# A change to a kernel

A Trainium2 kernel in raw Bass. Each change is traced through the code before it is run; then its result is given, and at the end why.

## The inputs

From the reference program:

~~~python
D_MODEL = 1024
BATCH = 1
SEQ = 128
DEPTH = 4
DEC_BATCH = 1
DEC_SEQ = 128
PAST_LEN = 128
GRID_W = 64
N_MIXERS = 4
N_HYENA = (DEPTH + 3) // 4
N_GLA = (DEPTH + 2) // 4
N_FNET = (DEPTH + 1) // 4
N_POOL = DEPTH // 4
HY_ORDER = 2
HY_BANDS = 8
HY_EMB = 1 + 2 * HY_BANDS
HY_FILTER_HIDDEN = 64
HY_FAST_DECAY = 0.3
HY_SLOW_DECAY = 1.5
HY_DECAY_TARGET = 1e-2
GLA_HEADS = 4
GLA_DK = D_MODEL // 2 // GLA_HEADS
GLA_DV = D_MODEL // GLA_HEADS
GLA_GATE_RANK = 16
GLA_GATE_NORMALIZER = 16.0
GLA_CHUNK = 64
FNET_GROUPS = 4
POOL_WINDOWS = (2, 4, 8, 16)
POOL_GROUP = D_MODEL // len(POOL_WINDOWS)
MOE_GROUPS = 4
MOE_PER_GROUP = 4
MOE_EXPERTS = MOE_GROUPS * MOE_PER_GROUP
MOE_HIDDEN = D_MODEL // 2
NORM_EPS = 1e-6
kernel_name = 'hybrid_diffusion_trunk_step'
~~~

The reference program's inputs, by name, type and shape:

~~~text
x_prompt: float32 [1, 128, 1024]
x_sample: float32 [1, 128, 1024]
state_gla: float32 [1, 1, 2, 4, 128, 256]
c: float32 [1, 1024]
c_ctx: float32 [1024]
w_ada: float32 [4, 1024, 6144]
b_ada: float32 [4, 6144]
norm_g: float32 [4, 2, 1024]
hy_w_in: float32 [1, 1024, 3072]
hy_b_in: float32 [1, 3072]
hy_conv_w: float32 [1, 3, 3072]
hy_conv_b: float32 [1, 3072]
hy_f_w1: float32 [1, 17, 64]
hy_f_b1: float32 [1, 64]
hy_f_freq: float32 [1, 64]
hy_f_w2: float32 [1, 64, 64]
hy_f_b2: float32 [1, 64]
hy_f_w3: float32 [1, 64, 4096]
hy_skip: float32 [1, 2, 1024]
hy_w_out: float32 [1, 1024, 1024]
hy_b_out: float32 [1, 1024]
gla_w_q: float32 [1, 1024, 512]
gla_w_k: float32 [1, 1024, 512]
gla_w_v: float32 [1, 1024, 1024]
gla_w_g: float32 [1, 1024, 1024]
gla_w_gk1: float32 [1, 2, 1024, 16]
gla_w_gk2: float32 [1, 2, 16, 512]
gla_b_gk: float32 [1, 2, 512]
gla_norm_g: float32 [1, 256]
gla_w_o: float32 [1, 1024, 1024]
fn_w_out: float32 [1, 1024, 1024]
fn_b_out: float32 [1, 1024]
pool_w: float32 [1, 4, 256, 256]
pool_b: float32 [1, 1024]
pool_scale: float32 [1, 1024]
moe_w_rg: float32 [4, 1024, 4]
moe_w_re: float32 [4, 1024, 16]
moe_w1: float32 [4, 16, 1024, 512]
moe_w3: float32 [4, 16, 1024, 512]
moe_w2: float32 [4, 16, 512, 1024]
final_g: float32 [1024]
~~~

## The kernel

This version passes the check below. Parts that the changes do not touch are left out, as marked.

~~~python
import math
from contextlib import ExitStack
import numpy as np
import concourse.bass as bass
from concourse import mybir
F32 = mybir.dt.float32
BF16 = mybir.dt.bfloat16
I32 = mybir.dt.int32
U8 = mybir.dt.uint8
ALU = mybir.AluOpType
ACT = mybir.ActivationFunctionType
AX = mybir.AxisListType
D = 1024
L = 128
G = 2
NT = G * L
P = 128
KD = D // P
LAYERS = 4
GRID_W = 64
EPS = 1e-6
HY_BANDS, HY_HID, HY_ORDER = 8, 64, 2
# ... lines 23 to 25 left out
EXPERTS, EGROUPS, FF = 16, 4, 512
SLOTS = 64
PAIRS = EXPERTS // 2
RING = 6
# ... lines 30 to 41 left out
def constants():
# ... lines 43 to 62 left out
    dft = np.concatenate([fwd_re, fwd_im, kf_im, kb_re, kb_im, kf_d, kb_d, inv_re, inv_im], axis=1)
    bands = np.linspace(1e-4, HY_BANDS - 1, HY_BANDS)
    a = (2 * np.pi * n / L)[:, None] * bands[None]
    pos = np.concatenate([(n / L)[:, None], np.cos(a), -np.sin(a)], axis=-1).T
    deltas = np.linspace(math.log(1e-2) / 1.5, math.log(1e-2) / 0.3, D)
    window = np.exp(-np.linspace(0, 1, L)[:, None] * np.abs(deltas)[None])
# ... lines 69 to 72 left out
    fnet = np.concatenate([cs, np.cos(tok) / math.sqrt(L * c), -np.sin(tok) / math.sqrt(L * c)], axis=1)
    def mean(length, k):
        m = np.zeros((length, length))
# ... lines 76 to 79 left out
    pool = []
    for g in range(G):
        for k in WINDOWS:
# ... lines 83 to 94 stand in the diff
def piece_stream(layers):
    ada = lambda at: [("ada", n // 3, n % 3, j) for n in ADA_AT[at] if n < 3 * layers for j in range(4)]
    halves = lambda name: [(name, 0), (name, 1)]
    lay = [ada("start") + sum([[("w_in", c), ("w_in", c + 1)] + ada(f"w_in{c + 1}") for c in (0, 2, 4)], [])
# ... lines 99 to 101 left out
           ada("fnet") + halves("fn"),
           [("pool", 0)]]
    used, out, at = [0] * RING, [], 0
    for i in range(layers):
        for what in lay[i]:
            slot = at % RING
# ... lines 108 to 114 left out
def build(nc, a, layers=LAYERS):
# ... lines 116 to 121 left out
    def s(name):
        if name not in sems:
            sems[name] = ctx.enter_context(nc.semaphore(name))
        return sems[name]
    def sb(name, shape, dt=F32):
        return ctx.enter_context(nc.sbuf_tensor(name, shape, dt))
    with ctx:
        ring = [sb(f"ring{i}", [P, PIECE]) for i in range(RING)]
        xT = sb("xT", [P, KD, G, L])
# ... lines 131 to 139 stand in the diff
        scale = sb("scale", [P, LAYERS, 2, KD, G])
        condT = sb("condT", [P, KD, 32])
        rstd = sb("rstd", [P, G, L])
        rows = sb("rows", [P, 512])
        small = sb("small", [P, 4])
        eps, one = small[:, 0:1], small[:, 1:2]
        rw = sb("rw", [P, KD, 20])
        mask = sb("mask", [P, 2, P], U8)
        over = sb("over", [1, 2], I32)
        bank = [ctx.enter_context(nc.psum_tensor(f"bank{i}", [P, 512], F32)) for i in range(8)]
        def ar(lo, *dims):
            n = int(np.prod(dims))
            v = arena[:, lo:lo + n]
            if len(dims) == 1:
                return v
            names = "abcd"[:len(dims)]
            return v.rearrange(f"p ({' '.join(names)}) -> p {' '.join(names)}",
                               **dict(zip(names, dims)))
        def vcol(name, lo, n=1):
            return vec[:, VEC[name] + lo:VEC[name] + lo + n]
# ... lines 160 to 167 left out
        xin = ar(15360, G, D)
        vrows = ar(17408, 4, P)
        w3f = ar(6144, 4096)
        kfb = ar(10240, 2, HY_ORDER, D)
        win = ar(14336, D)
        spec = ar(0, 3, HY_ORDER, D)
        uT = ar(6144, 24, G, L)
        zt = ar(12288, G, D)
        prod = ar(14336, D)
        ysp = ar(15360, 2, D)
# ... lines 178 to 183 stand in the diff
        sil = ar(3072, FF)
        hid = ar(3584, FF)
        hidT = ar(4096, 4, P)
        yv = ar(4608, D)
        sel = ar(5632, G, 2, SLOTS)
# ... lines 189 to 195 stand in the diff
        rt = ar(6800, 1024)
        yb = ar(14336, 4, NT)
        fnp = ar(8192, G, 4, 512)
        fnm = ar(12288, KD, G, L)
        plr = ar(8192, G, 4, 256)
        qT, kT = ar(0, HEADS, G, L), ar(1024, HEADS, G, L)
        vrow = ar(2048, G, D)
        gT = ar(4096, KD, NT)
# ... lines 204 to 231 left out
        r_mx, r_rd = rtv(176, 1), rtv(177, 4)
# ... lines 233 to 263 left out
        def expert_load(sp, kind, e, i, first_expert, full):
            slot = moe_slots[i][2 * kind + e]
            dst = piece(slot, KD, FF) if kind < 2 else piece(slot, 4, D)
            src = expert_dram[kind][bass.ds(first_expert + e, 1)].rearrange("o p k n -> p (o k) n")
            sp.dma_start(dst, src).then_inc(s(f"{full}{slot if full == 'full' else 2 * kind + e}"), 16)
        def needed_rounds(eng, i):
            eng.wait_ge(s("rounds_known"), i + 1)
            return eng.value_load(over[0:1, 0:1], min_val=1, max_val=NT // SLOTS)
# ... lines 272 to 281 left out
        def vector_loads(eng, part):
            for name, t, r, n in vec_layout()[part::2]:
                dst = vrows[r:r + n, t, :]
# ... lines 285 to 287 left out
                elif name in ("hy_f_b1", "hy_f_freq", "hy_f_b2"):
                    src, dst = a[name], vrows[r:r + 1, t, 0:HY_HID]
# ... lines 290 to 297 left out
                eng.dma_start(dst, src).then_inc(s("vrows_loaded"), 16)
        @block.sync
        def _(sp):
# ... lines 301 to 318 left out
            for what, slot, nth in stream:
                if what[0] != "moe":
                    slot_free(slot)
                    src, n = source(what)
                    sp.dma_start(piece(slot, n, 512) if what[0] != "pool" else piece(slot, n, 256), src) \
                        .then_inc(s(f"full{slot}"), 16)
# ... lines 325 to 331 left out
                with sp.Fori(1, PAIRS) as p:
                    for kind in range(3):
                        sem, v = used_up("", kind, 1)
                        sp.wait_ge(sem, (PAIRS * i + p) * v)
                        for e in range(2):
                            expert_load(sp, kind, e, i, EXPERTS * i + p * 2, "full")
                rounds = needed_rounds(sp, i)
                def one_round(b):
                    for kind in range(3):
                        sem, v = used_up("", kind, 1)
                        sp.wait_ge(sem, PAIRS * (i + 1) * v)
# ... lines 343 to 349 left out
                for kind in range(3):
                    for e in range(2):
                        last[moe_slots[i][2 * kind + e]] = (USED[kind], PAIRS * (i + 1) * (2 if kind == 2 else 1))
# ... lines 353 to 356 left out
            if layers > 1:
                sp.wait_ge(s("state_stored"), 32)
# ... lines 359 to 370 stand in the diff
            for w, name in enumerate(("wq", "wk")):
                slot = arrived((name, 0))
                for h in range(HEADS):
                    w8 = piece(slot, KD, 512)
                    for k in range(KD):
                        last = mm(half(4 * w + h), w8[:, k, h * P:h * P + P], hT[:, k].rearrange("p g t -> p (g t)"),
# ... lines 377 to 382 left out
            for h in range(2):
                slot = arrived(("wv", h))
# ... lines 385 to 391 left out
            for m in range(KD):
                if m % 4 == 0:
                    slot = arrived(("wg", m // 4))
# ... lines 395 to 449 left out
            for h in range(HEADS):
                dst = bank[4 + h // 2][:, (h % 2) * NT:(h % 2) * NT + NT]
# ... lines 452 to 466 left out
        def _(pe):
            reg = fb_count(pe, "pe_extra_pairs")
            def arrived(what):
                slot, nth = where[what]
                pe.wait_ge(s(f"full{slot}"), 16 * (nth + 1))
                return slot
            def ada(i, q):
# ... lines 474 to 477 left out
                for k in range(KD):
                    for j in range(4):
                        last = mm(bank[7][32 * j:32 * j + 32, :], condT[:, k, :], piece(slots[j], KD, 512)[:, k, :],
# ... lines 481 to 483 left out
                for t in range(4):
                    last = tr(bank[7][:, t * P:t * P + P], rows[:, t * P:t * P + P], ident)
                last.then_inc(s("ada_tr"), 1)
            def ada_at(point):
# ... lines 488 to 502 stand in the diff
                last.then_inc(s(done), 1)
            def residual(i, name, rhs=None):
                for m in range(KD):
                    if m % 4 == 0:
                        slot = arrived((name, m // 4))
# ... lines 508 to 513 stand in the diff
                    slot = moe_slots[i][n]
                    if pre == "":
                        pe.wait_ge(s(f"full{slot}"), (p + (nbase[n] + 1)) * 16)
# ... lines 517 to 524 left out
                def pair(p, more):
# ... lines 526 to 528 left out
                    for kind, done in ((0, "h1_mm"), (1, "h3_mm")):
# ... lines 530 to 538 left out
                        last.then_inc(s(pre + done), 1)
# ... lines 540 to 573 left out
                for m in range(4):
                    mm(bank[m][:], zeros[:], zeros[:, 0:1].broadcast_to([P, 512]), start=True, stop=False, skip_group_check=True)
                pe.wait_ge(s(pre + "sel_ready"), b + 1)
                gather(None)
                with pe.Fori(0, PAIRS - 1) as p:
# ... lines 579 to 589 stand in the diff
                for g in range(G):
                    for k in range(KD):
                        last = tr(bank[2 * g + k // 4][:, (k % 4) * P:(k % 4) * P + P], hT[:, k, g], ident)
                    if g == 0:
                        last.then_inc(s("htok_tr"), 1)
                        pe.wait_ge(s("logits"), i + 1)
                        for gg in range(G):
                            lt = tr(bank[5][:, gg * 32:gg * 32 + 20], lraw[0:20, gg * P:gg * P + P], ident[0:20, 0:20])
                        lt.then_inc(s("logits_tr"), 1)
# ... lines 599 to 612 stand in the diff
                    moe_round("fb_", b, i)
                further_rounds(pe, i, rounds, reg, one_round)
            pe.wait_ge(s("base_loaded"), 16)
            pe.wait_ge(s("vrows_loaded"), 16 * len(vec_layout()))
            for t in range(4):
                last = tr(bank[4][:, t * P:t * P + P], vrows[:, t, :], ident)
# ... lines 619 to 625 left out
            dft = [cm[:, n * P:n * P + P] for n in range(9)]
            FRE, FIM, KFI, KBR, KBI, KFD, KBD, IRE, IIM = dft
            pe.wait_ge(s("filter_loaded"), 16 * 3)
            mm(bank[5][0:HY_HID, 0:L], fsmall[0:HY_EMB, 1, 0:HY_HID], fsmall[0:HY_EMB, 0, :]).then_inc(s("f_mm"), 1)
            pe.wait_ge(s("f_sin"), 1)
            mm(bank[5][0:HY_HID, 0:L], fsmall[0:HY_HID, 2, 0:HY_HID], fsmall[0:HY_HID, 4, :]).then_inc(s("f_mm"), 1)
# ... lines 632 to 640 left out
            pe.wait_ge(s("x_copied"), 4)
            norm(0)
            def spectra(w):
                mf, mb_ = ((FRE, KBR), (KFI, KBI), (KFD, KBD))[w]
                for o in range(HY_ORDER):
                    for h in range(2):
# ... lines 647 to 649 left out
                        mm(bank[c % 4][:], mf, kfb[:, 0, o, h * 512:h * 512 + 512], start=True, stop=False)
                        mm(bank[c % 4][:], mb_, kfb[:, 1, o, h * 512:h * 512 + 512], start=False, stop=True) \
                            .then_inc(s("spec_mm"), 1)
            for w in range(3):
# ... lines 654 to 668 stand in the diff
            def to_rows(n):
                if n < 2:
                    pe.wait_ge(s("conv_ready"), 8)
                if n:
                    pe.wait_ge(s("zt_ready"), 2 * n)
                if n > 1:
                    pe.wait_ge(s("z_ready"), n - 1)
# ... lines 676 to 678 left out
            def forward(n):
                pe.wait_ge(s("zt_ready"), 2 * n + 2)
                if n:
                    pe.wait_ge(s("prods"), 4 * n)
# ... lines 683 to 686 left out
            def inverse(n):
                pe.wait_ge(s("yspec"), 2 * n + 2)
                pe.wait_ge(s("zt_ready"), min(2 * n + 4, 8))
                if n:
                    pe.wait_ge(s("z_ready"), n)
                for k in range(KD):
                    dst = bank[4 + k // 4][:, (k % 4) * P:(k % 4) * P + P]
# ... lines 694 to 707 left out
            ada_at("conv1")
            forward(3)
            inverse(2)
            ada_at("conv2")
            inverse(3)
            pe.wait_ge(s("z_ready"), 4)
# ... lines 714 to 725 stand in the diff
                    for r in range(4):
                        n = 4 * g + r
# ... lines 728 to 733 stand in the diff
                pe.wait_ge(s("fn_rows"), 8)
                for m in range(KD):
                    for g in range(G):
                        dst = half(m)[:, g * L:g * L + L]
                        rws = fnp[:, g, m // 2]
                        mm(dst, rws[:, (m % 2) * P:(m % 2) * P + P], cl, start=True, stop=False)
                        last = mm(dst, rws[:, 256 + (m % 2) * P:256 + (m % 2) * P + P], sl, start=False, stop=True)
# ... lines 741 to 743 left out
                residual(2, "fn", rhs=fnm)
                moe(2)
# ... lines 746 to 753 stand in the diff
                    for r in range(4):
# ... lines 755 to 760 stand in the diff
                pe.wait_ge(s("pool_rows"), 4)
                for m in range(KD):
                    for g in range(G):
# ... lines 764 to 769 stand in the diff
                pe.wait_ge(s("final_ready"), g + 1)
                for k in range(KD):
                    last = tr(bank[2 * g + k // 4][:, (k % 4) * P:(k % 4) * P + P], hT[:, k, g], ident)
                last.then_inc(s("out_tr"), 1)
        @block.scalar
        def _(act):
            reg = fb_count(act, "act_extra_pairs")
            act_fn = nc.scalar.activation
            chained = [0]
            def chain(ins):
                chained[0] += 1
                ins.then_inc(s("act_chain"), 1)
                act.wait_ge(s("act_chain"), chained[0])
# ... lines 783 to 798 stand in the diff
                    act.wait_ge(s("normed"), KD * n + k + 1)
                    act_fn(hT[:, k, 0], hT[:, k, 0], ACT.Identity, bias=mod[:, i, 24 * w + k, 0:1],
                           scale=scale[:, i, w, k, 0:1]).then_inc(s("h0_ready"), 1)
            def residual(i, bias, src):
                for m in range(KD):
                    act.wait_ge(s("res_mm"), KD * i + m + 1 if i < 3 else KD * i + (m | 1) + 1)
                    if m >= 4:
# ... lines 806 to 811 stand in the diff
                for h in range(2):
                    act_fn(xg[:, 4 * h:4 * h + 4], psum_tok(6 + h, 4), ACT.Copy).then_inc(s(pre + "xg_ready"), 1)
            def moe_round(pre, b):
                def pair(p, more):
                    n = b + p
                    act.wait_ge(s(pre + "h1_mm"), n + 1)
                    act.wait_ge(s(pre + "hid_ready"), n)
                    act_fn(sil[:], bank[4][:], ACT.Silu).then_inc(s(pre + "sil_ready"), 1)
                    if more:
                        evac(pre, n + 1)
                    act.wait_ge(s(pre + "selT_mm"), n + 1)
                    act.wait_ge(s(pre + "scattered"), n)
                    act_fn(selT[:], bank[5][:, 0:NT], ACT.Copy).then_inc(s(pre + "selT_ready"), 1)
                    act.wait_ge(s(pre + "y_mm"), n * 2 + 1)
                    act_fn(yv[:, 0:512], bank[6][:], ACT.Copy).then_inc(s(pre + "yv_lo"), 1)
                evac(pre, b)
                with act.Fori(0, PAIRS - 1) as p:
# ... lines 829 to 835 stand in the diff
                for g in range(G):
                    act.wait_ge(s("htok_tr"), 2 * i + g + 1)
                    for h in range(2):
                        last = act_fn(htok[:, g, h * 512:h * 512 + 512], bank[2 * g + h][:], ACT.Copy)
# ... lines 840 to 847 stand in the diff
                    moe_round("fb_", b)
                    act.wait_ge(s("fb_rounds_added"), b // PAIRS + 1)
                further_rounds(act, i, rounds, reg, one_round)
            act.wait_ge(s("vec_ready"), 1)
            act.wait_ge(s("cond_ready"), 1)
            for g, name in enumerate(("c_ctx", "c")):
                act_fn(condT[:, :, g], vcol(name, 0, KD), ACT.Silu).then_inc(s("cond_ready"), 1)
            for n in range(2):
                act.wait_ge(s("f_arg"), n + 1)
                act_fn(fsmall[0:HY_HID, 4 + n, :], fsmall[0:HY_HID, 3, :], ACT.Sin).then_inc(s("f_sin"), 1)
# ... lines 858 to 866 left out
            for m in range(24):
                act.wait_ge(s("win_mm"), m + 1)
                if m >= 4:
                    act.wait_ge(s("conv_ready"), m - 3)
                act_fn(up[:, m % 4, :, 1:L + 1], bank[m % 4][:, 0:NT].rearrange("p (g t) -> p g t", g=G), ACT.Identity,
                       bias=vcol("hy_b_in", m)).then_inc(s("up_ready"), 1)
            for n in range(4):
                act.wait_ge(s("zt_tr"), n + 1)
                for h in range(2):
                    act_fn(zt[:, n % 2, h * 512:h * 512 + 512], bank[4 + h][:], ACT.Copy).then_inc(s("zt_ready"), 1)
            residual(0, "hy_b_out", quarter)
            moe(0)
            if layers > 1:
                norm(2)
                shift(2)
                for b in range(2):
                    act.wait_ge(s("gla_proj"), b + 1)
                    act_fn(qT[:, 2 * b:2 * b + 2], bank[b][:].rearrange("p (h g t) -> p h g t", h=2, g=G),
                           ACT.Copy, scale=DK ** -0.5).then_inc(s("qk_ready"), 1)
                def gate_logs(d):
# ... lines 887 to 896 left out
                    act_fn(gt[:], gt[:], ACT.Ln, bias=one).then_inc(s("gate_ln"), 1)
                def gate_k(d):
                    act.wait_ge(s("gate_cum"), 2 * d + 1)
                    act_fn(e2[:], gt[:], ACT.Exp, scale=-1.0 / 16).then_inc(s("k_exp"), 1)
                    act.wait_ge(s("gate_cum"), 2 * d + 2)
                    act_fn(gx[:], gx[:], ACT.Exp, scale=1.0 / 16).then_inc(s("k_exp"), 1)
                def gate_q(d):
                    if d:
                        act.wait_ge(s("upd_read"), 3)
                    act_fn(e1[:], gt[:], ACT.Exp, scale=1.0 / 16).then_inc(s("q_exp"), 1)
# ... lines 907 to 917 left out
                for m in range(KD):
                    act.wait_ge(s("gla_proj"), 9 + m)
                    act_fn(gT[:, m], bank[m % 4][:, 0:NT], ACT.Silu).then_inc(s("g_ready"), 1)
                gate_logs(1)
                def k_rows(d):
                    for g in range(G):
                        act.wait_ge(s("kd_tr"), 2 * d + g + 1)
                        act_fn(kdr[:, g], psum_tok(6, 4), ACT.Copy).then_inc(s("kdr_ready"), 1)
# ... lines 926 to 935 left out
                for b in range(2):
                    v = ors[:, 2 * b:2 * b + 2].rearrange("p h t -> p (h t)")
                    chain(act_fn(v, bank[4 + b][:], ACT.Ln, bias=eps, scale=1.0 / DV))
                    act_fn(v, v, ACT.Exp, scale=-0.5).then_inc(s("ors_ready"), 1)
                residual(1, None, quarter)
                moe(1)
            if layers > 2:
                norm(4)
                shift(4)
                for n in range(8):
                    act.wait_ge(s("fn_ch_mm"), n + 1)
                    act_fn(fnp[:, n // 4, n % 4], bank[n % 4][:], ACT.Copy).then_inc(s("fn_rows"), 1)
# ... lines 948 to 964 left out
        def _(dve):
# ... lines 966 to 969 left out
            def chain(ins):
                chained[0] += 1
                ins.then_inc(s("dve_chain"), 1)
                dve.wait_ge(s("dve_chain"), chained[0])
            def ada(i, q):
# ... lines 975 to 979 left out
                dst = mod[:, i, 16 * q:16 * q + 16].rearrange("p (j t) g -> p j t g", j=4)
                bia = b_ada(i, 16 * q, 16).rearrange("p (j t) -> p j t", j=4).unsqueeze(3).broadcast_to([P, 4, 4, G])
                tt(dst, src, bia, ALU.add).then_inc(s("mod_ready"), 1)
                dve.wait_ge(s("mod_ready"), n + 1)
                if q != 1:
                    w = q // 2
                    ng = vcol("norm_g", 16 * i + 8 * w, KD).unsqueeze(2).broadcast_to([P, KD, G])
                    chain(stt(scale[:, i, w], mod[:, i, 24 * w + 8:24 * w + 16], 1.0, ng, ALU.add, ALU.mult))
            def ada_at(point):
# ... lines 989 to 997 stand in the diff
                    if k:
                        dve.wait_ge(s("normed"), KD * n + k)
                        ts(hT[:, k - 1, 1], hT[:, k - 1, 1], scale[:, i, w, k - 1, 1:2],
                           mod[:, i, 24 * w + k - 1, 1:2], ALU.mult, ALU.add).then_inc(s("h1_ready"), 1)
            def residual(i, gate):
                for m in range(KD):
# ... lines 1004 to 1007 left out
                    last.then_inc(s("x_added"), 1)
            g1 = lambda i: lambda m, g: mod[:, i, 16 + m, g:g + 1]
            def build_sel(pre, n, p):
                r = rank[:, :, bass.ds(p * 2, 2)].unsqueeze(3).broadcast_to([P, G, 2, SLOTS])
                io = iota.unsqueeze(1).unsqueeze(1).broadcast_to([P, G, 2, SLOTS])
                tt(sel[:], io, r, ALU.is_equal).then_inc(s(pre + "sel_ready"), 1)
            def moe_round(pre, b, i):
                def pair(p, more):
                    n = b + p
                    dve.wait_ge(s(pre + "sel_ready"), n + 1)
                    dve.wait_ge(s(pre + "selT_mm"), n)
                    c = comb[:, :, bass.ds(p * 2, 2)].unsqueeze(3).broadcast_to([P, G, 2, SLOTS])
                    tt(selw[:], sel[:], c, ALU.mult).then_inc(s(pre + "selw_ready"), 1)
                    if more:
                        dve.wait_ge(s(pre + "gathered"), n + 1)
                        dve.wait_ge(s(pre + "selw_ready"), n + 1)
                        build_sel(pre, n + 1, p + 1)
                    dve.wait_ge(s(pre + "sil_ready"), n + 1)
                    dve.wait_ge(s(pre + "h3_mm"), n + 1)
                    dve.wait_ge(s(pre + "hidT_mm"), n)
                    tt(hid[:], sil[:], bank[5][:], ALU.mult).then_inc(s(pre + "hid_ready"), 1)
                    dve.wait_ge(s(pre + "hidT_mm"), n + 1)
                    dve.wait_ge(s(pre + "y_mm"), n * 2)
                    v.tensor_copy(hidT[:], psum_tok(4, 4)).then_inc(s(pre + "hidT_ready"), 1)
# ... lines 1032 to 1038 stand in the diff
                for m in range(KD):
                    if m in (0, 2, 4):
                        dve.wait_ge(s(pre + "summed"), b // PAIRS * 3 + m // 2 + 1)
                    elif m == 6:
                        dve.wait_ge(s(pre + "scattered"), b + PAIRS)
                    for g in range(G):
                        last = stt(xT[:, m, g], half(m)[:, g * L:g * L + L], mod[:, i, 40 + m, g:g + 1],
                                   xT[:, m, g], ALU.mult, ALU.add)
                    if pre == "":
                        last.then_inc(s("x_added"), 1)
                if pre:
                    last.then_inc(s("fb_rounds_added"), 1)
# ... lines 1051 to 1055 left out
            def moe(i):
# ... lines 1057 to 1073 left out
                tt(memb.rearrange("p g (q e) -> p g q e", q=4), r_og.unsqueeze(3).broadcast_to([P, G, 4, 4]),
                   r_mt.unsqueeze(2).broadcast_to([P, G, 4, 4]), ALU.mult).then_inc(s("members"), 1)
# ... lines 1076 to 1078 left out
                chain(stt(r_w2, r_de, 1.0, r_sg, ALU.add, ALU.mult))
                chain(v.reciprocal(r_w1, r_w2))
                chain(tt(r_w2, r_w1, r_de, ALU.mult))
                chain(tt(r_wt, r_o1, b4(r_w1), ALU.mult))
                chain(tt(r_key, r_o2, b4(r_w2), ALU.mult))
                chain(tt(r_wt, r_wt, r_key, ALU.add))
# ... lines 1085 to 1099 stand in the diff
                    ts(rank[:], rank[:], -float(SLOTS), None, ALU.add).then_inc(s("fb_rank"), 1)
                    dve.wait_ge(s("fb_rank"), b // PAIRS + 1)
                    moe_round("fb_", b, i)
                    dve.wait_ge(s("fb_rounds_added"), b // PAIRS + 1)
                further_rounds(dve, i, rounds, reg, one_round)
# ... lines 1105 to 1110 stand in the diff
            dve.wait_ge(s("vec_tr"), 1)
            v.tensor_copy(vec[:], bank[4][:, 0:VECS]).then_inc(s("vec_ready"), 1)
            for b in range(4):
                dve.wait_ge(s("x_tr"), b + 1)
                v.tensor_copy(xT[:, 2 * b:2 * b + 2], bank[b][:].rearrange("p (k g t) -> p k g t", k=2, g=G)) \
                    .then_inc(s("x_copied"), 1)
# ... lines 1117 to 1124 left out
            for n, bias in enumerate(("hy_f_b1", "hy_f_b2")):
# ... lines 1126 to 1134 left out
                chain(stt(arg, turns, -c3, arg, ALU.mult, ALU.add))
                pi = 3.1415925
                ts(arg, arg, pi, -pi, ALU.min, ALU.max).then_inc(s("f_arg"), 1)
            for c in range(8):
                dve.wait_ge(s("f3_mm"), c + 1)
                if c == 0:
                    dve.wait_ge(s("window_loaded"), 16)
# ... lines 1142 to 1147 stand in the diff
            dve.wait_ge(s("vec_tr"), 1)
            v.memset(up[:, :, :, 0:1], 0.0)
            v.memset(up[:, :, :, L + 1:L + 2], 0.0).then_inc(s("up_clear"), 1)
            for m in range(24):
# ... lines 1152 to 1154 left out
                u, src = uT[:, m], up[:, m % 4]
                w = lambda t: vcol("hy_conv_w", 24 * t + m)
                chain(ts(u, src[:, :, 0:L], w(0), vcol("hy_conv_b", m), ALU.mult, ALU.add))
                chain(stt(u, src[:, :, 1:L + 1], w(1), u, ALU.mult, ALU.add))
                stt(u, src[:, :, 2:L + 2], w(2), u, ALU.mult, ALU.add).then_inc(s("conv_ready"), 1)
                if m in (7, 15):
                    ada_at(f"w_in{m // 4}")
            def products(n):
                dve.wait_ge(s("zf_mm"), n + 1)
                for w, (ka, kb) in enumerate(((0, 1), (1, 2))):
                    if n or w:
                        dve.wait_ge(s("yspec"), 2 * n + w)
                    for dst, first, kk in ((prod, 0, ka), (prod2, 2, kb)):
                        for h in range(2):
                            last = tt(dst[:, h * 512:h * 512 + 512], bank[first + h][:],
                                      spec[:, kk, n // 2, h * 512:h * 512 + 512], ALU.mult)
                        last.then_inc(s("prods"), 1)
            def gated(n):
                dve.wait_ge(s("zi_mm"), n + 1)
                dve.wait_ge(s("skip_ready"), n + 1)
                x_o = 8 * (n // 2 + 1)
                for h in range(2):
                    sk = vskip.rearrange("p (k t) -> p k t", k=KD)[:, 4 * h:4 * h + 4]
                    chain(tt(sk, sk, psum_tok(4 + h, 4), ALU.add))
                    last = tt(uT[:, 4 * h:4 * h + 4, n % G], sk, uT[:, x_o + 4 * h:x_o + 4 * h + 4, n % G], ALU.mult)
                last.then_inc(s("z_ready"), 1)
            ada_at("w_in5")
            products(0)
            ada_at("conv0")
            products(1)
            gated(0)
            products(2)
            gated(1)
            ada_at("conv1")
            products(3)
            gated(2)
            ada_at("conv2")
# ... lines 1192 to 1194 left out
            if layers > 1:
                norm(2)
                dve.wait_ge(s("gk1_mm"), 1)
                v.tensor_copy(gk1[0:32, :], bank[4][0:32, 0:NT]).then_inc(s("gk1_ready"), 1)
                fl = lambda x: x.rearrange("p h g t -> p (h g t)")
                def cumulate(d):
# ... lines 1201 to 1209 left out
                    if d == 0:
                        v.tensor_tensor_scan(gt[:], reset[:], gx[:], 0.0, ALU.mult, ALU.add).then_inc(s("gate_cum"), 1)
# ... lines 1212 to 1219 left out
                def keys(d):
                    dve.wait_ge(s("qk_ready"), 4)
                    dve.wait_ge(s("k_exp"), 2 * d + 1)
                    tt(fl(ke), fl(kT), e2[:], ALU.mult).then_inc(s("qke_ready"), 1)
# ... lines 1224 to 1226 left out
                    tt(fl(kdT), fl(kT), gx[:], ALU.mult).then_inc(s("kd_ready"), 1)
                def queries(d):
# ... lines 1229 to 1231 left out
                    tt(fl(qe), fl(qT), e1[:], ALU.mult).then_inc(s("qke_ready"), 1)
# ... lines 1233 to 1296 left out
            if layers > 2:
                norm(4)
                ada_at("fnet")
                residual(2, g1(2))
                moe(2)
            if layers > 3:
                norm(6)
                gs = rtv(200, KD, G)
# ... lines 1305 to 1311 stand in the diff
                last.then_inc(s("final_ready"), 1)
            for g in range(G):
# ... lines 1314 to 1318 left out
        def _(pool):
# ... lines 1320 to 1327 left out
                pool.dma_start(rw[:, :, 4:20], a["moe_w_re"][i].rearrange("(k p) n -> p k n", p=P)) \
                    .then_inc(s("rw_loaded"), 16)
            load_router(0)
            pool.wait_ge(s("conv_ready"), 24)
            for n in range(4):
                for w, op in enumerate((ALU.subtract, ALU.add)):
                    pool.wait_ge(s("prods"), 4 * n + 2 * w + 2)
                    if n:
                        pool.wait_ge(s("zi_mm"), n)
                    v.tensor_tensor(ysp[:, w], prod[:], prod2[:], op).then_inc(s("yspec"), 1)
                if n:
                    pool.wait_ge(s("z_ready"), n)
                for k in range(KD):
                    last = v.tensor_scalar(vskip[:, k * P:k * P + P], uT[:, k, n % G], vcol("hy_skip", 8 * (n // 2) + k),
                                           None, ALU.mult)
                last.then_inc(s("skip_ready"), 1)
            if layers > 1:
                pool.wait_ge(s("x_added"), KD)
                v.memset(wg2[0:32], 0.0).then_inc(s("wg2_clear"), 1)
                pool.wait_ge(s("wg2_clear"), 1)
                for d in range(2):
# ... lines 1349 to 1359 left out
            if layers > 2:
                pool.wait_ge(s("x_added"), KD * 3)
# ... lines 1362 to 1364 left out
            if layers > 3:
                pool.wait_ge(s("x_added"), KD * 5)
# ... lines 1367 to 1391 left out
~~~

## The check

Each version is built for the chip and then run in the instruction-level simulator with its race detector on. The run must end, and the outputs must be finite and agree with the reference within bounds. A version can fail by a data race, a semaphore race, a deadlock, NaN or inf, wrong values, a read of memory that it has not written, or a refusal by the build. The simulator fills memory that was never written with NaN and refuses most reads of bytes that still belong to an earlier tile.

## Change 1, to the kernel above

~~~diff
--- before.py
+++ after.py
@@ -83,12 +83,12 @@
             m = mean(L, k) if g == 0 else np.kron(mean(L // GRID_W, k), mean(GRID_W, k))
             pool.append((m - np.eye(L)).T)
     pool = np.concatenate(pool, axis=1)
-    base = np.concatenate([np.eye(P), np.triu(np.ones((P, P)), 1), np.tile(np.arange(SLOTS), (P, 1)),
+    base = np.concatenate([np.eye(P), np.tile(np.arange(SLOTS), (P, 1)),
                            np.tile(np.arange(4, 0, -1), (P, 1))], axis=1)
     s, t = np.arange(P)[:, None] % CH, np.arange(P)[None]
     same = (np.arange(P)[:, None] // CH) == (t // CH)
     mask = np.concatenate([same & (s <= t % CH), same & (s >= t % CH)], axis=1).astype(np.uint8)
-    out = {"base": base, "dft": dft, "pos": pos, "window": window, "fnet": fnet, "pool": pool}
+    out = {"base": base, "upper": np.triu(np.ones((P, P)), 1), "dft": dft, "pos": pos, "window": window, "fnet": fnet, "pool": pool}
     return {k: v.astype(np.float32) for k, v in out.items()} | {"mask": mask}
 ADA_AT = {"start": [0], "w_in1": [1], "w_in3": [2], "w_in5": [3], "conv0": [4], "conv1": [5], "conv2": [6],
           "queries": [7], "values": [8], "gates": [9], "between": [10], "fnet": [11]}
@@ -131,9 +131,10 @@
         hT = sb("hT", [P, KD, G, L])
         arena = sb("arena", [P, 20480])
         cm = sb("cm", [P, 1280])
-        base = sb("base", [P, 324])
-        ident, upper, iota, tie = base[:, 0:128], base[:, 128:256], base[:, 256:320], base[:, 320:324]
+        base = sb("base", [P, 196])
+        ident, iota, tie = base[:, 0:128], base[:, 128:192], base[:, 192:196]
         ones = sb("ones", [P, P])
+        ones16, upper16 = sb("ones16", [P, P], BF16), sb("upper16", [P, P], BF16)
         zeros = sb("zeros", [P, P], BF16)
         vec = sb("vec", [P, VECS])
         mod = sb("mod", [P, LAYERS, 48, G])
@@ -178,6 +179,7 @@
         up = ar(17408, 4, G, L + 2)
         vskip = ar(17408, D)
         prod2 = ar(18448, D)
+        upper = ar(19472, P)
         fsmall = ar(18448, 8, P)
         htok = ar(0, G, D)
         xg = ar(2048, KD, P)
@@ -189,7 +191,7 @@
         selw = ar(5888, G, 2, SLOTS)
         selT = ar(6144, NT)
         comb = ar(6400, G, EXPERTS)
-        memb = ar(6432, G, EXPERTS)
+        memb = ar(6432, EXPERTS).bitcast(BF16).rearrange("p (g n) -> p g n", g=G)
         rank = ar(6464, G, EXPERTS)
         lraw = ar(6496, NT)
         lg = ar(6752, G, 20)
@@ -359,12 +361,11 @@
             sp.wait_ge(s("stored"), 32)
         mm = nc.tensor.matmul
         tr = nc.tensor.transpose
-        def pe_gla(pe, arrived, ada_at, norm, project, residual):
+        def pe_gla(pe, arrived, ada_at, norm, h_ready, project, residual):
             norm(2)
-            pe.wait_ge(s("h0_ready"), KD * 3)
-            pe.wait_ge(s("h1_ready"), KD * 3)
             pe.wait_ge(s("cm1_loaded"), 16 * 4)
             for k in range(KD):
+                h_ready(2, k)
                 last = mm(bank[4][0:32, 0:NT], wg1[:, k, :], hT[:, k].rearrange("p g t -> p (g t)"),
                           start=k == 0, stop=k == KD - 1)
             last.then_inc(s("gk1_mm"), 1)
@@ -488,15 +489,23 @@
                 for n in ADA_AT[point]:
                     if n < 3 * layers:
                         ada(n // 3, n % 3)
+            def sum_squares(n, k):
+                pe.wait_ge(s("squares"), KD * n + k + 1)
+                ins = mm(bank[6][:, 0:NT], ones[:], hT[:, k].rearrange("p g t -> p (g t)"),
+                         start=k == 0, stop=k == KD - 1)
+                if k == KD - 1:
+                    ins.then_inc(s("square_sum"), 1)
             def norm(n):
                 for k in range(KD):
-                    pe.wait_ge(s("squares"), KD * n + k + 1)
-                    last = mm(bank[6][:, 0:NT], ones[:], hT[:, k].rearrange("p g t -> p (g t)"),
-                              start=k == 0, stop=k == KD - 1)
-                last.then_inc(s("square_sum"), 1)
-            def project(dst, slot, t, done, rhs=None):
+                    sum_squares(n, k)
+            def h_ready(n, k):
+                pe.wait_ge(s("h0_ready"), KD * n + k + 1)
+                pe.wait_ge(s("h1_ready"), KD * n + k + 1)
+            def project(dst, slot, t, done, rhs=None, n=None):
                 w = piece(slot, KD, 512)
                 for k in range(KD):
+                    if n is not None:
+                        h_ready(n, k)
                     last = mm(dst, w[:, k, t * P:t * P + P],
                               (hT[:, k] if rhs is None else rhs[:, k]).rearrange("p g t -> p (g t)"),
                               start=k == 0, stop=k == KD - 1)
@@ -508,6 +517,9 @@
                     if m >= 4:
                         pe.wait_ge(s("y_biased"), KD * i + m - 3)
                     project(bank[m % 4][:, 0:NT], slot, m % 4, "res_mm", rhs)
+                    if m:
+                        sum_squares(2 * i + 1, m - 1)
+                sum_squares(2 * i + 1, KD - 1)
             def moe_round(pre, b, i):
                 nbase = moe_uses[i] if pre == "" else None
                 def filled(n, p):
@@ -579,11 +591,9 @@
                     pair(p, True)
                 pair(PAIRS - 1, False)
             def moe(i):
-                norm(2 * i + 1)
-                pe.wait_ge(s("h0_ready"), KD * (2 * i + 2))
-                pe.wait_ge(s("h1_ready"), KD * (2 * i + 2))
                 pe.wait_ge(s("rw_loaded"), 32 * (i + 1))
                 for k in range(KD):
+                    h_ready(2 * i + 1, k)
                     last = mm(bank[4][0:20, 0:NT], rw[:, k, :], hT[:, k].rearrange("p g t -> p (g t)"),
                               start=k == 0, stop=k == KD - 1)
                 last.then_inc(s("logits_mm"), 1)
@@ -599,14 +609,14 @@
                 last.then_inc(s("htok_tr"), 1)
                 pe.wait_ge(s("members"), i + 1)
                 mb = [memb[:, g, :] for g in range(G)]
-                mm(bank[4][:, 0:16], upper, mb[0], start=True, stop=True)
-                mm(bank[4][:, 16:32], upper, mb[1], start=True, stop=False)
-                mm(bank[4][:, 16:32], ones[:], mb[0], start=False, stop=True)
-                mm(bank[4][:, 32:48], ones[:], mb[0], start=True, stop=False)
-                mm(bank[4][:, 32:48], ones[:], mb[1], start=False, stop=True).then_inc(s("ranks_mm"), 1)
-                rounds = needed_rounds(pe, i)
+                mm(bank[4][:, 0:16], upper16[:], mb[0], start=True, stop=True)
+                mm(bank[4][:, 16:32], upper16[:], mb[1], start=True, stop=False)
+                mm(bank[4][:, 16:32], ones16[:], mb[0], start=False, stop=True)
+                mm(bank[4][:, 32:48], ones16[:], mb[0], start=True, stop=False)
+                mm(bank[4][:, 32:48], ones16[:], mb[1], start=False, stop=True).then_inc(s("ranks_mm"), 1)
                 pe.wait_ge(s("htok_ready"), 2 * (i + 1))
                 moe_round("", PAIRS * i, i)
+                rounds = needed_rounds(pe, i)
                 def one_round(b):
                     pe.wait_ge(s("x_added"), KD * (2 * i + 2))
                     pe.wait_ge(s("fb_rounds_added"), b // PAIRS)
@@ -654,15 +664,13 @@
                 spectra(w)
             pe.wait_ge(s("cond_ready"), 3)
             ada_at("start")
-            pe.wait_ge(s("h0_ready"), KD)
-            pe.wait_ge(s("h1_ready"), KD)
             pe.wait_ge(s("spec_ready"), 12)
             for m in range(24):
                 if m % 4 == 0:
                     slot = arrived(("w_in", m // 4))
                 if m >= 4:
                     pe.wait_ge(s("up_ready"), m - 3)
-                project(bank[m % 4][:, 0:NT], slot, m % 4, "win_mm")
+                project(bank[m % 4][:, 0:NT], slot, m % 4, "win_mm", n=0 if m == 0 else None)
                 if m in (7, 15):
                     ada_at(f"w_in{m // 4}")
             pe.wait_ge(s("up_ready"), 24)
@@ -714,12 +722,10 @@
             residual(0, "w_out", rhs=uT)
             moe(0)
             if layers > 1:
-                pe_gla(pe, arrived, ada_at, norm, project, residual)
+                pe_gla(pe, arrived, ada_at, norm, h_ready, project, residual)
                 moe(1)
             if layers > 2:
                 norm(4)
-                pe.wait_ge(s("h0_ready"), KD * 5)
-                pe.wait_ge(s("h1_ready"), KD * 5)
                 pe.wait_ge(s("cm2_loaded"), 16)
                 cg, cl, sl = cm[:, 0:1024].rearrange("p (k n) -> p k n", k=2), cm[:, 1024:1152], cm[:, 1152:1280]
                 for g in range(G):
@@ -728,6 +734,8 @@
                         if n >= 4:
                             pe.wait_ge(s("fn_rows"), n - 3)
                         for k in range(2):
+                            if g == 0:
+                                h_ready(4, 2 * r + k)
                             last = mm(bank[n % 4][:], hT[:, 2 * r + k, g], cg[:, k, :], start=k == 0, stop=k == 1)
                         last.then_inc(s("fn_ch_mm"), 1)
                 ada_at("fnet")
@@ -746,8 +754,6 @@
             if layers > 3:
                 norm(6)
                 slot = arrived(("pool", 0))
-                pe.wait_ge(s("h0_ready"), KD * 7)
-                pe.wait_ge(s("h1_ready"), KD * 7)
                 pe.wait_ge(s("cm3_loaded"), 16)
                 pw = piece(slot, KD, 256)
                 for g in range(G):
@@ -755,6 +761,8 @@
                         n = 4 * g + r
                         dst = bank[n // 2][:, (n % 2) * 256:(n % 2) * 256 + 256]
                         for k in range(2):
+                            if g == 0:
+                                h_ready(6, 2 * r + k)
                             last = mm(dst, hT[:, 2 * r + k, g], pw[:, 2 * r + k, :], start=k == 0, stop=k == 1)
                         if r % 2:
                             last.then_inc(s("pool_hw"), 1)
@@ -764,6 +772,9 @@
                         last = mm(half(m)[:, g * L:g * L + L], plr[:, g, m // 2, (m % 2) * P:(m % 2) * P + P],
                                   cm[:, (4 * g + m // 2) * P:(4 * g + m // 2) * P + P])
                     last.then_inc(s("res_mm"), 1)
+                    if m:
+                        sum_squares(7, m - 1)
+                sum_squares(7, KD - 1)
                 moe(3)
             norm(2 * layers)
             for g in range(G):
@@ -783,16 +794,24 @@
             act.dma_start(base[:], a["c_base"]).then_inc(s("base_loaded"), 16)
             act.wait_ge(s("vrows_clear"), 1)
             vector_loads(act, 0)
+            act.dma_start(upper, a["c_upper"]).then_inc(s("upper_loaded"), 16)
+            def square(n, k):
+                if n:
+                    act.wait_ge(s("x_added"), KD * (n - 1) + k + 1)
+                else:
+                    act.wait_ge(s("x_copied"), k // 2 + 1)
+                act_fn(hT[:, k], xT[:, k], ACT.Square).then_inc(s("squares"), 1)
+            def load_sqrt_table():
+                act_fn(small[:, 2:3], one, ACT.Sqrt)
+            def root(n):
+                act.wait_ge(s("square_sum"), n + 1)
+                act_fn(rstd[:].rearrange("p g t -> p (g t)"), bank[6][:, 0:NT], ACT.Sqrt, bias=eps, scale=1.0 / D) \
+                    .then_inc(s("root_ready"), 1)
             def norm(n):
+                load_sqrt_table()
                 for k in range(KD):
-                    if n:
-                        act.wait_ge(s("x_added"), KD * (n - 1) + k + 1)
-                    else:
-                        act.wait_ge(s("x_copied"), k // 2 + 1)
-                    act_fn(hT[:, k], xT[:, k], ACT.Square).then_inc(s("squares"), 1)
-                act.wait_ge(s("square_sum"), n + 1)
-                chain(act_fn(rstd[:].rearrange("p g t -> p (g t)"), bank[6][:, 0:NT], ACT.Ln, bias=eps, scale=1.0 / D))
-                act_fn(rstd[:], rstd[:], ACT.Exp, scale=-0.5).then_inc(s("rstd_ready"), 1)
+                    square(n, k)
+                root(n)
             def shift(n):
                 i, w = n // 2, n % 2
                 for k in range(KD):
@@ -806,6 +825,11 @@
                         act.wait_ge(s("x_added"), KD * 2 * i + m - 3)
                     ins = dict(bias=vcol(bias, m)) if bias else {}
                     act_fn(yb[:, m % 4], src(m), ACT.Identity, **ins).then_inc(s("y_biased"), 1)
+                    if m == 0:
+                        load_sqrt_table()
+                    else:
+                        square(2 * i + 1, m - 1)
+                square(2 * i + 1, KD - 1)
             quarter = lambda m: bank[m % 4][:, 0:NT]
             def evac(pre, n):
                 act.wait_ge(s(pre + "gathered"), n + 1)
@@ -829,7 +853,7 @@
                     pair(p, True)
                 pair(PAIRS - 1, False)
             def moe(i):
-                norm(2 * i + 1)
+                root(2 * i + 1)
                 shift(2 * i + 1)
                 act.wait_ge(s("logits_mm"), i + 1)
                 act_fn(lraw[0:20, :], bank[4][0:20, 0:NT], ACT.Copy).then_inc(s("logits"), 1)
@@ -840,8 +864,8 @@
                     last.then_inc(s("htok_ready"), 1)
                     act.wait_ge(s("route_in"), 2 * i + g + 1)
                     act_fn(*route_exp[g], ACT.Exp).then_inc(s("route_exp"), 1)
+                moe_round("", PAIRS * i)
                 rounds = needed_rounds(act, i)
-                moe_round("", PAIRS * i)
                 def one_round(b):
                     act.wait_ge(s("x_added"), KD * (2 * i + 2))
                     act.wait_ge(s("fb_rounds_added"), b // PAIRS)
@@ -989,9 +1013,12 @@
                 for n in ADA_AT[point]:
                     if n < 3 * layers:
                         ada(n // 3, n % 3)
+            def reciprocal_root(n):
+                dve.wait_ge(s("root_ready"), n + 1)
+                chain(v.reciprocal(rstd[:], rstd[:]))
             def norm(n):
                 i, w = n // 2, n % 2
-                dve.wait_ge(s("rstd_ready"), n + 1)
+                reciprocal_root(n)
                 for k in range(KD + 1):
                     if k < KD:
                         tt(hT[:, k], xT[:, k], rstd[:], ALU.mult).then_inc(s("normed"), 1)
@@ -1032,7 +1059,8 @@
                     dve.wait_ge(s(pre + "y_mm"), n * 2 + 2)
                     dve.wait_ge(s(pre + "scattered"), n)
                     v.tensor_copy(yv[:, 512:1024], bank[7][:]).then_inc(s(pre + "yv_hi"), 1)
-                build_sel(pre, b, 0)
+                if pre:
+                    build_sel(pre, b, 0)
                 with dve.Fori(0, PAIRS - 1) as p:
                     pair(p, True)
                 pair(PAIRS - 1, False)
@@ -1085,15 +1113,16 @@
                 chain(tt(comb.rearrange("p g (q e) -> p g q e", q=4), r_og.unsqueeze(3).broadcast_to([P, G, 4, 4]),
                          r_wt.unsqueeze(2).broadcast_to([P, G, 4, 4]), ALU.mult))
                 dve.wait_ge(s("ranks_mm"), i + 1)
+                v.reduce_max(r_mx, bank[4][:, 32:48], AX.X)
                 chain(stt(r_rk, bank[4][:, 0:32].rearrange("p (g e) -> p g e", g=G), 1.0, memb, ALU.add, ALU.mult))
                 chain(ts(rank[:], r_rk, -1.0, None, ALU.add))
-                chain(v.reduce_max(r_mx, bank[4][:, 32:48], AX.X))
+                build_sel("", PAIRS * i, 0)
                 for j in range(3):
                     chain(ts(r_rd[:, j:j + 1], r_mx, float(SLOTS * (j + 1)), None, ALU.is_gt))
                 chain(ts(r_rd[:, 3:4], r_rd[:, 0:1], 1.0, r_rd[:, 1:2], ALU.add, ALU.add))
                 tt(over[0:1, 0:1], r_rd[0:1, 3:4], r_rd[0:1, 2:3], ALU.add).then_inc(s("rounds_known"), 1)
+                moe_round("", PAIRS * i, i)
                 rounds = needed_rounds(dve, i)
-                moe_round("", PAIRS * i, i)
                 def one_round(b):
                     dve.wait_ge(s("x_added"), KD * (2 * i + 2))
                     dve.wait_ge(s("fb_rounds_added"), b // PAIRS)
@@ -1105,6 +1134,7 @@
             v.memset(vrows[:], 0.0).then_inc(s("vrows_clear"), 1)
             v.memset(ones[:], 1.0)
             v.memset(zeros[:], 0.0)
+            v.memset(ones16[:], 1.0)
             v.memset(eps, EPS)
             v.memset(one, 1.0)
             v.memset(condT[:], 0.0).then_inc(s("cond_ready"), 1)
@@ -1142,6 +1172,8 @@
                 h = c % 2
                 tt(kfb[:, c // 4, (c // 2) % 2, h * 512:h * 512 + 512], bank[4 + c % 2][:],
                    win[:, h * 512:h * 512 + 512], ALU.mult).then_inc(s("kfb_ready"), 1)
+            dve.wait_ge(s("upper_loaded"), 16)
+            v.tensor_copy(upper16[:], upper)
             ada_at("start")
             norm(0)
             dve.wait_ge(s("x_tr"), 4)
@@ -1305,7 +1337,7 @@
                 chain(tt(gs, mod[:, 3, 16:24], vcol("pool_scale", 0, KD).unsqueeze(2).broadcast_to([P, KD, G]), ALU.mult))
                 residual(3, lambda m, g: gs[:, m, g:g + 1])
                 moe(3)
-            dve.wait_ge(s("rstd_ready"), 2 * layers + 1)
+            reciprocal_root(2 * layers)
             for g in range(G):
                 for k in range(KD):
                     last = stt(hT[:, k, g], xT[:, k, g], vcol("final_g", k), rstd[:, g], ALU.mult, ALU.mult)
~~~

### Trace

1. The hunks, in order.
- `constants()`: `triu` leaves `c_base` and becomes its own `upper` input.
- Buffers: `base` 324→196 columns; new bf16 `ones16`, `upper16`; new arena view `upper = ar(19472, P)`.
- `memb` becomes a bf16 view of 16 words at 6432.
- `pe_gla`, the projections and the FNet/pool stages: bulk `h0_ready`/`h1_ready` waits become `h_ready(n, k)`.
- PE `norm` is split into `sum_squares` (bank 6). PE `residual` and the pool matmul loop now call it with the index one behind.
- PE `moe`: `norm` removed, bf16 rank matmuls, `needed_rounds` after `moe_round`.
- ACT: `square`, `load_sqrt_table`, `root`. `residual` emits the squares and `moe` only the root. `rstd_ready` becomes `root_ready`.
- DVE: `reciprocal_root`, earlier `reduce_max`, hoisted `build_sel`, `needed_rounds` moved, `ones16` and `upper16` written.

2. Does `upper` collide with a neighbour? `up` ends at 17408+1040 = 18448, and `prod2` and `fsmall` both end at 18448+1024 = 19472. `upper` covers 19472–19600, inside 20480, so the printed views are disjoint from it. It is loaded with `.then_inc(s("upper_loaded"), 16)`. DVE waits for 16 before `v.tensor_copy(upper16[:], upper)`, which satisfies the full DMA count.

3. Are the bf16 operands ready and legal? `memb` holds 16 fp32 words = 32 bf16 = 2×16, ending at 6448, before `rank` at 6464. Both matmul operands are now bf16 with values 0 or 1, exact with fp32 accumulation in PSUM. `ones16` and `upper16` are written by DVE long before its `members` increment, and VectorE is a strict FIFO. PE waits for `members` before reading any of the three.

4. Does hoisting `build_sel` or dropping the early `needed_rounds` expose bank 4? Previously PE waited on `rounds_known` before its expert round. Now DVE does `reduce_max`, then the chained `stt`, then the chained `rank`, and only then `build_sel`, which increments `sel_ready`. PE's zero matmuls touch banks 0–3 after `htok_ready`, and PE then waits `sel_ready >= b + 1`. Both bank 4 reads therefore precede that increment. `r_mx` is read after two later chained waits; whether `r_rk` overlaps word 176 is left out.

5. Could `over` be rewritten before a late `value_load`? DVE writes the next layer's value after `ranks_mm`, which PE issues after its own load, and after `route_exp`, which ACT issues after its own. These two keep their order through those semaphores.

6. Do the root and its reciprocal match? ACT writes `rstd` by Sqrt and increments `root_ready`. DVE waits n+1 and chains `reciprocal` in place, so the multiplies see the result. For n=2·layers the same function is called. The dummy Sqrt writes `small[:, 2:3]`, which neither `eps` nor `one` uses.

7. Does the interleave in layer 0 make progress? PE m=0: project, `res_mm` = 1, no sum. PE m=1: project, `res_mm` = 2, then `sum_squares(1, 0)` waits `squares >= 9`. ACT m=0 waits `res_mm >= 1`, writes `yb`, `y_biased` = 1. ACT m=1 waits 2, writes `yb`, and calls `square(1, 0)`, waiting `x_added >= 1`, which DVE can reach from the first `yb`. `squares` becomes 9 and PE goes on.
A middle trip, m=4: PE projects into bank 0 once `y_biased >= 1`, `res_mm` = 5, then waits for square 3. ACT m=4 needs `res_mm >= 5` and then issues square 3. The last square and sum, index 7, come after both loops. No cycle for i < 3.

8. Does layer 3 run the same way? There the ACT wait differs: `KD * i + m + 1 if i < 3 else KD * i + (m | 1) + 1`. For i=3 ACT waits for pairs: m=0 and m=1 need 26, m=2 and m=3 need 28. PE's pool loop increments `res_mm` once per m, after the g loop, and then does `if m: sum_squares(7, m - 1)`. Before layer 3, `res_mm` = 24 and `squares` = 56 (n = 0 to 6).
- PE m=0: `res_mm` = 25. PE m=1: `res_mm` = 26, then it waits `squares >= 57`.
- ACT m=0 passes on 26 and writes `yb` 0. ACT m=1 passes on 26, writes `yb` 1, and runs `square(7, 0)` after `x_added`. `squares` = 57 and PE resumes.
- PE m=2: `res_mm` = 27, then `sum_squares(7, 1)` waits `squares >= 58`.
- ACT m=2 waits `res_mm >= 24 + 3 + 1 = 28` before its `yb`, and only after that would it run `square(7, 1)`.
PE must finish m=3 to give 28, but it stands in front of m=3 waiting for 58. ACT must pass 28 to give 58.

9. Can another line supply square 58 or the 28th increment? `square` is a new name, called only in ACT `norm` and `residual`, and ACT's `moe` no longer calls `norm`. The layer 3 call site lies in left-out lines 948–964, unaltered by the diff, so it cannot call `square` itself. DVE calls `residual(3, …)`, and the `i < 3 else` branch exists for that layer. `res_mm` in this layer comes from the printed pool loop alone. DVE cannot help: `square(7, 1)` is behind ACT's blocked wait in queue order. The cycle holds on every schedule.

10. Does a square overwrite `hT` while a residual projection still reads it? Layer 0 uses `rhs=uT`, layer 2 `rhs=fnm`, and the pool loop reads `plr`. The layer 1 call is left out, so its operand is unknown and nothing is concluded.

11. Are the per-k `h_ready` waits enough? In FNet and pool, g=0 walks r=0..3, k=0..1, covering index 2r+k from 0 to 7, so g=1 needs no new wait. In `w_in`, m=0 covers all eight.

12. Weighing: the new buffers and the rank path close with the quoted waits. The certain fault is the PE/ACT cycle in layer 3: PE waits for square 58 while ACT waits for `res_mm` 28, each needing the other. Neither side can be reordered, so the forecast is a deadlock, with only the unseen layer 1 operand able to precede it.

Verdict before the run: it deadlocks (chance of passing: 3 in 100).

### Result

The version deadlocked.

~~~text
DeadlockException: Deadlock detected!
simulate(): machine quiescent with 56 timeline(s) still parked — deadlock:
  core 0 I-4030: parked on SemWait { wait: SyncWait { sync_type: semaphore, id: 142, ant_name: Some("squares"), wait_mode: sem_ge_imm, wait_value: Some(58), wait_reg: None }, receive_overhead_ns: 29 }
  core 0 I-5576: parked on SemWait { wait: SyncWait { sync_type: semaphore, id: 114, ant_name: Some("res_mm"), wait_mode: sem_ge_imm, wait_value: Some(28), wait_reg: None }, receive_overhead_ns: 8 }
[cut]
~~~

## Trying a fix

Step 8 found it: PE is parked on `squares` 58 in `sum_squares(7, 1)`, ACT on `res_mm` 28. The message is cut after these two. ACT's pair wait stays; PE's sums must trail its pool loop by two indices instead of one.

~~~diff
--- before.py
+++ after.py
@@ -773,7 +773,8 @@
                                   cm[:, (4 * g + m // 2) * P:(4 * g + m // 2) * P + P])
                     last.then_inc(s("res_mm"), 1)
-                    if m:
-                        sum_squares(7, m - 1)
-                sum_squares(7, KD - 1)
+                    if m >= 2:
+                        sum_squares(7, m - 2)
+                for k in range(KD - 2, KD):
+                    sum_squares(7, k)
                 moe(3)
             norm(2 * layers)
~~~

After `m = 2`, PE needs `squares` 57, which ACT issues on `res_mm` 26. After `m = 3`, it needs 58, behind the 28 just supplied. Later pairs repeat this, and the last two sums follow the loop. All eight sums remain in order, with one `square_sum` increment. Bank 6 and storage are unchanged. The remaining risk is a fault in layer 3's expert stage or the final norm that the deadlock hid; earlier layers exercise similar code. Chance of passing: 88 in 100.

The patched version passed the check.

The patch cures the cycle and keeps `square`, `root` and layer 3's interleave; it gives up one place of overlap, since sum 5 now comes after the last of the pool loop's matmuls. The pass confirms order and values in the simulator; the patched version was not run on a chip. "must trail its pool loop by two" is too strong: taking the sums for `m - 2` and `m - 1` after each odd `m` would also break the cycle.

## Why change 1 failed

The rule comes from the code and the runs: each queue runs its waits in order, so two queues stop for good when each waits for an increment that stands behind the other's wait. Before the change, PE took the sums in `moe`'s `norm(2 * i + 1)`, after the whole pool loop, so every pair was complete before PE waited for a square.

The waits are the program's own, so a chip would hang too; the Trainium skill's page "Debugging Trainium Hangs" lists unsatisfiable semaphore waits as a cause. Not run on a chip.

The trace in hindsight. The forecast of a deadlock was right, and step 8 decided it. Its "Before layer 3" is loose, since `norm(6)`, which brings `squares` from 48 to 56, is layer 3's own first norm. Step 9 closed the other suppliers.

Step 5 holds for the two readers it names, PE and ACT, whose loads the change moves. DVE's wait for `route_exp` is not printed, but PE's printed wait for `logits` before the rank matmuls orders ACT's load as well. It is incomplete: `sp` also calls `needed_rounds(sp, i)`, a reader that the step does not treat and that the diff leaves where it was.

Step 9 leaned on left-out lines for the layer 3 call in ACT; the message bears it out, since the parked `res_mm` value fits that branch. Step 4 left `r_rk` against `r_mx` open and step 10 the layer 1 operand. Step 12 is therefore wrong to say that the rank path closes and that only the layer 1 operand could come before the deadlock. The failing run stopped before its outputs could be compared. The patched version leaves both places as the change made them and passed, so neither brought a fault that the check sees.

To carry over. When a loop on one engine waits, between its trips, for work of another engine that itself waits for groups of those trips, write out both engines' wait values for one whole group, and check that no increment the loop waits for stands behind a wait that needs a later trip of the loop.
